# A change to a kernel

A Trainium2 kernel in raw Bass. Each change is traced through the code before it is run; then its result is given, and at the end why.

## The inputs

From the reference program:

~~~python
D_MODEL = 1024
BATCH = 1
SEQ = 256
DEPTH = 1
DEC_BATCH = 8
DEC_SEQ = 1
PAST_LEN = 256
PAGE_SIZE = 128
H_A = 4
DK_A = 128
DV_A = 128
W_A = H_A * DV_A
HGRN_CHUNK = 64
H_B = 4
DK_B = 64
DV_B = 2 * DK_B
QK_B = H_B * 2 * DK_B
W_B = H_B * DV_B
Q_BLOCK = 128
NEG_INF = -1e30
N_EXPERTS = 32
TOP_K = 4
D_FF = D_MODEL
SWIGLU_LIMIT = 7.0
SWIGLU_ALPHA = 1.702
MOE_BLOCK = 128
EPS = 1e-6
IN_SPLITS = (W_A, 2 * W_A, 3 * W_A, 4 * W_A, 4 * W_A + QK_B, 4 * W_A + 2 * QK_B,
             4 * W_A + 2 * QK_B + W_B, 4 * W_A + 2 * QK_B + W_B + D_MODEL)
D_IN = 4 * W_A + 2 * QK_B + W_B + 2 * D_MODEL
kernel_name = 'hgrn2_diffattn_moe_decoder_step'
~~~

The reference program's inputs, by name, type and shape:

~~~text
x_prompt: float32 [1, 256, 1024]
x_sample: float32 [8, 1, 1024]
cache_k: float32 [1, 20, 128, 4, 128]
cache_v: float32 [1, 20, 128, 4, 128]
state_hgrn: float32 [1, 8, 4, 128, 128]
page_table: int32 [8, 2]
c_prompt: float32 [1, 1024]
c_sample: float32 [8, 1024]
w_mod: float32 [1, 1024, 6144]
b_mod: float32 [1, 6144]
g_pre_mix: float32 [1, 1024]
g_post_mix: float32 [1, 1024]
g_pre_ffn: float32 [1, 1024]
g_post_ffn: float32 [1, 1024]
w_in: float32 [1, 1024, 5632]
hgrn_lb: float32 [2, 512]
g_hgrn: float32 [1, 4, 128]
lam_q1: float32 [1, 64]
lam_k1: float32 [1, 64]
lam_q2: float32 [1, 64]
lam_k2: float32 [1, 64]
g_subln: float32 [1, 128]
w_proj_a: float32 [1, 512, 1024]
w_proj_b: float32 [1, 512, 1024]
w_out: float32 [1, 1024, 1024]
w_router: float32 [1, 1024, 32]
b_router: float32 [1, 32]
w_gate_up: float32 [1, 32, 1024, 2048]
b_gate_up: float32 [1, 32, 2048]
w_down: float32 [1, 32, 1024, 1024]
b_down: float32 [1, 32, 1024]
~~~

## The kernel

This version passes the check below. Parts that the changes do not touch are left out, as marked.

~~~python
import math
from contextlib import ExitStack
import numpy as np
import concourse.bass as bass
from concourse import mybir
F32 = mybir.dt.float32
BF16 = mybir.dt.bfloat16
I32 = mybir.dt.int32
U32 = mybir.dt.uint32
ALU = mybir.AluOpType
ACT = mybir.ActivationFunctionType
AX = mybir.AxisListType.X
P = 128
D = 1024
KC = D // P
TP = 256
NS = 8
T = TP + NS
NCH = 3
# ... lines 20 to 23 left out
NHC = TP // CHUNK
# ... lines 25 to 27 left out
E = 32
TOPK = 4
M = 32
MAXB = E + T * TOPK // M + 1
# ... lines 32 to 38 left out
UNIT = 4096
# ... lines 40 to 53 left out
def constants():
    c = np.zeros((P, NCONST), np.float32)
    def put(name, a):
        at, w = CONST[name]
# ... lines 58 to 67 left out
    for h in range(H):
        for lo, q0, n in ((0, 0, 128), (128, 128, 256)):
            dist = (q0 + p)[:, None] - np.arange(n)[None, :]
            bias[:, h, lo:lo + n] = np.where(dist >= 0, -slopes[h] * dist, NEG)
    put("bias", bias.reshape(P, -1))
    put("scan", np.tile((np.arange(T) % CHUNK != 0) & (np.arange(T) < TP), (P, 1)))
# ... lines 74 to 93 left out
for _i, _u in enumerate(IN_ORDER):
# ... lines 95 to 100 left out
UNIT_AT = {u: n for n, u in enumerate(UNITS)}
# ... lines 102 to 108 left out
AUX = {n: i for i, n in enumerate(AUX_ORDER)}
PROJ_ORDER = [n for u in IN_ORDER for n in IN_NAMES[u]]
PROJ = {n: i for i, n in enumerate(PROJ_ORDER)}
NPROJ = len(PROJ_ORDER)
def build(nc, a, o):
    ctx = ExitStack()
    with ctx:
# ... lines 116 to 118 left out
        def S(name):
            if name not in sems:
                sems[name] = ctx.enter_context(nc.semaphore(name))
            return sems[name]
# ... lines 123 to 126 left out
        at = 12 * SLOT
# ... lines 128 to 160 left out
        tab = sb("tab", [1, E + 2], I32)
# ... lines 162 to 166 left out
        PB = [ctx.enter_context(nc.psum_tensor(f"PB{i}", [P, 512], F32)) for i in range(8)]
        def C(name, rows=P):
            at, w = CONST[name]
            return cst[0:rows, at:at + w]
# ... lines 171 to 180 left out
        at = base + 4096 + H * T
# ... lines 182 to 236 left out
        at = 0
        for n, w in (("ssq", 3), ("rs", 3), ("lb", 12), ("omlb", 4), ("lam", 8), ("egl", 16), ("nm", 16),
                     ("l", 16), ("r", 16), ("snm", 1), ("sl", 1), ("sr", 1), ("top", 24), ("idx", 24),
                     ("idf", 24), ("ge", 12), ("gs", 3), ("gr", 3), ("g", 12), ("grel", 12),
                     ("nb", 32), ("incl", 32), ("cmp", 32), ("first", NCH), ("y2", 6), ("vaT", 32), ("vbT", 32),
# ... lines 242 to 245 left out
        def sv(n, lo=0, hi=None, rows=P, r0=0):
            s, w = sm[n]
            return small[r0:rows, s + lo:s + (w if hi is None else hi)]
        mo = {}
# ... lines 250 to 255 left out
        mo["y_part"] = cst[:, CONST["scan"][0] - 64:CONST["scan"][0] + 448]
        mo["eq"] = attf[:, 0:NCH * TOPK * M]
        mo["Pm"] = attf[:, 384:384 + NCH * M]
        mo["PgT"] = attf[:, 480:480 + T]
# ... lines 260 to 279 left out
        x1r = big[:, 3 * UNIT:3 * UNIT + NCH * D].rearrange("p (c d) -> p c d", c=NCH)
        g2r = big[:, 4 * UNIT:4 * UNIT + 2 * D].rearrange("p (s d) -> p s d", s=2)
        outr = big[:, 5 * UNIT:5 * UNIT + NCH * D].rearrange("p (c d) -> p c d", c=NCH)
        out_sq = big[:, 2 * UNIT:2 * UNIT + 512]
        acc_of = {(0, 0): PB[0], (0, 1): PB[1], (1, 0): PB[2], (1, 1): PB[3]}
        GU = PB[4]
        DN, MISC, ACC2 = (PB[5 + ((AUX["pos"] + 1) + i) % 3] for i in range(3))
        def acc(c, half):
            return acc_of[c, half][:, :]
# ... lines 289 to 317 left out
        def _(sp):
# ... lines 319 to 339 left out
            for n, u in enumerate(UNITS):
# ... lines 341 to 348 left out
                elif u[0] == "sc":
                    src = wmod[:, 2 * u[1]:2 * u[1] + 2, D:2 * D]
                    dst = dst.rearrange("p (k n) -> p k n", k=2)
                elif u[0] == "in":
                    src = win[:, :, u[1] * 512 + u[2] * 256:u[1] * 512 + (u[2] + 1) * 256]
                    dst = dst.rearrange("p (k n) -> p k n", k=KC)
                elif u[0] == "pb":
# ... lines 356 to 365 left out
                if u == ("wo", 1):
# ... lines 367 to 369 left out
                    sp.wait_ge(S("out_stored"), 32)
# ... lines 371 to 376 left out
            for n in range(1, 4):
                load_unit(n)
            sp.wait_ge(S("merge_free"), 2 * KC)
            load_unit(7)
            sp.wait_ge(S("wo_half_used"), 1)
            load_unit(4)
            sp.wait_ge(S("yo_full"), 4)
            load_unit(5)
            sp.wait_ge(S("x_spilled"), 32)
            sp.wait_ge(S("x1_half"), 2 * NCH)
            sp.wait_ge(S("aux_full"), AUX["xa1"] + 1)
            load_unit(6)
            sp.wait_ge(S("aux_full"), AUX["rt1"] + 1)
            load_unit(9)
            sp.wait_ge(S("tab_ready"), 1)
            for n in range(NSLOT, NLOAD):
                e, u = (n - NSLOT) // NU, (n - NSLOT) % NU
                if n == NSLOT or u == 0:
                    before = sp.value_load(used_tab[0:1, e:e + 1], min_val=0, max_val=NU * MAXB)
                sp.wait_ge(S("w_used"), before + (u + 1))
                if n < NLOAD - 1:
                    load_unit(n)
                else:
                    src = a["w_down"][0, E - 1, 4 * P:8 * P, :].rearrange("(p r) n -> p (r n)", r=4)
                    for i, (r0, r1) in enumerate(LAST_ROWS):
                        cols = slice(r0 * D, r1 * D)
                        sp.dma_start(unit_slot(n)[:, cols], src[:, cols]).then_inc(S(f"piece{i}_landed"), 16)
            before = sp.value_load(used_tab[0:1, E - 2:E - 1], min_val=0, max_val=NU * MAXB)
            sp.wait_ge(S("w_used"), before + NU)
            sp.dma_start(x1r[:, 0:2, :], x_spill[0:TP, :].rearrange("(c p) d -> p c d", p=P)).then_inc(S("x1_back"), 16)
            sp.dma_start(g2r[:, 0, :], bass.AP(g_rows.tensor, 9 * D, [[0, P], [1, D]])).then_inc(S("g2_loaded"), 16)
            for j in range(4):
# ... lines 409 to 415 stand in the diff
            sp.wait_ge(S("samples_stored"), 64)
        @block.gpsimd
        def _(pool):
            pool.dma_start(pgt[0:1, :], a["page_table"].rearrange("(a b) n -> a (b n)", a=1)).then_inc(S("pg_loaded"), 16)
            pool.dma_start(mod[0:4, 0, :].rearrange("j (s n) -> j s n", s=2),
                           bass.AP(a["b_mod"].tensor, 0, [[256, 4], [D, 2], [1, 256]])).then_inc(S("bmod_loaded"), 16)
            pool.memset(mod[:, 1:3, :], 0.0).then_inc(S("zeroed"), 1)
            pool.wait_ge(S("hT_ready"), KC)
            pool.wait_ge(S("sh1_landed"), 32)
            pool.wait_ge(S("zeroed"), 1)
            for j in range(4):
                src = bass.AP(a["b_mod"].tensor, 2048 + j * 512, [[0, 9], [2048, 2], [1, 512]])
                pool.dma_start(mod[32 * j:32 * j + 9, 1:3, :], src).then_inc(S("bmod_loaded"), 16)
            for i, n in enumerate(("lam_q1", "lam_k1", "lam_q2", "lam_k2")):
                pool.dma_start(lamv[:, i, :], bass.AP(a[n].tensor, 0, [[0, P], [1, 64]])).then_inc(S("lam_loaded"), 16)
            pool.dma_start(bias_f[:, 0:2 * D], a["b_gate_up"][0]).then_inc(S("bias_loaded"), 16)
            for j in range(4):
                g = a["g_post_mix"] if j < 2 else a["g_post_ffn"]
                src = bass.AP(g.tensor, (j % 2) * 512, [[0, 32], [1, 512]])
                pool.dma_start(gpost[32 * j:32 * j + 32, :], src).then_inc(S("gpost_loaded"), 16)
            for j in range(2):
                src = bass.AP(a["g_pre_ffn"].tensor, j * 512, [[0, 32], [1, 512]])
                pool.dma_start(gpre[32 * j:32 * j + 32, :], src).then_inc(S("gpost_loaded"), 16)
            pool.dma_start(wr[:, :, :], a["w_router"][0].rearrange("(k p) e -> p k e", p=P)).then_inc(S("wr_loaded"), 16)
            pool.dma_start(br[:, :], bass.AP(a["b_router"].tensor, 0, [[0, P], [1, E]])).then_inc(S("wr_loaded"), 16)
            st_in = a["state_hgrn"][0].rearrange("b h k v -> h k b v")
            st_out = o[7][0].rearrange("b h k v -> h k b v")
            pool.wait_ge(S("pg_loaded"), 16)
            def pages(b, dst, cache, sem):
                for g in range(NPG):
                    page = pool.value_load(pgt[0:1, b * NPG + g:b * NPG + g + 1], min_val=0,
                                           max_val=a["cache_k"].shape[1] - 1)
# ... lines 448 to 480 left out
            for which, (g, first) in enumerate(((1, 0), (2, 2), (1, 2), (2, 0))):
# ... lines 482 to 491 left out
            for which, parts in ((3, ffn_scale_s), (2, ffn_shift_s)):
                for lo, hi, dst in parts:
                    pool.dma_start(dst, g_rows[which, 1:9, lo:hi]).then_inc(S("ffn_loaded"), 16)
            for which, parts in ((2, ffn_shift), (3, ffn_scale)):
                for lo, hi, dst in parts:
                    pool.dma_start(dst, bass.AP(g_rows.tensor, which * 9 * D + lo, [[0, P], [1, hi - lo]])
                                   ).then_inc(S("ffn_loaded"), 16)
            pool.wait_ge(S("x1_ready"), 1)
            pool.dma_start(x_spill[TP:T, :], x[0:NS, 2, :]).then_inc(S("x_spilled"), 16)
# ... lines 501 to 503 left out
            pool.dma_start(x_spill[P:TP, :], x1_last).then_inc(S("last_spilled"), 16)
# ... lines 505 to 507 left out
            for lo, hi, row in ffn_shift:
                pool.tensor_tensor(xn[:, 1, lo:hi], xn[:, 1, lo:hi], row, ALU.add).then_inc(S("h2_ready"), 1)
# ... lines 510 to 512 left out
            for j in range(4):
                for half in range(2):
                    pool.dma_start(b_down[half][32 * j:32 * j + 32, :], a["b_down"][0, :, half * 512:(half + 1) * 512]
                                   ).then_inc(S("bdown_loaded"), 16)
        @block.tensor
        def _(pe):
# ... lines 519 to 532 left out
            def first_mods(bank, i, kind):
                if i == 0:
                    pe.wait_ge(S("bmod_loaded"), 16)
                    pe.wait_ge(S("cT_ready"), 1)
                    for j in range(4):
                        pe.matmul(bank[32 * j:32 * j + 32, 0:256], ident[0:4, j:j + 1].to_broadcast([4, 32]),
                                  mod[0:4, 0, kind * 256:(kind + 1) * 256], start=True, stop=False,
                                  tile_position=(0, 32 * j))
# ... lines 541 to 562 left out
            def first_unit_shift():
                bank = begin("r4")
                pe.wait_ge(S("SH1p_ready"), 1)
                for half in range(2):
                    w = unit("in", FIRST, half)
                    for k in range(KC):
                        j = k % 4
                        mm = pe.matmul(bank[32 * j:32 * j + 32, half * 256:(half + 1) * 256], SH1p[:, k, :],
# ... lines 571 to 588 left out
            def mods_after(u, half):
                for _ in range(MODS_AFTER[2 * IN_ORDER.index(u) + half]):
# ... lines 591 to 602 left out
            def in_T(u, *between):
                for j, name in enumerate(IN_NAMES[u]):
# ... lines 605 to 621 left out
            def in_tok(u, *between):
                names = IN_NAMES[u]
                banks = [proj_bank(n) for n in names]
                for half in range(2):
                    w = unit("in", u, half)
                    for c in range(2):
                        for k in range(KC):
                            mm = pe.matmul(banks[c][:, half * 256:(half + 1) * 256], hT[:, k, c * P:(c + 1) * P],
                                           w[:, k * 256:(k + 1) * 256], start=(k == 0), stop=(k == KC - 1))
                        if half:
                            mm.then_inc(S("proj_full"), 1)
                        for step in between[3 * half + c]:
                            step[0](*step[1:])
                    for k in range(KC):
                        j = k % 4
                        mm = pe.matmul(banks[2][32 * j:32 * j + 32, half * 256:(half + 1) * 256], hT[:, k, T - 32:T],
                                       w[:, k * 256:(k + 1) * 256], start=(k < 4), stop=(k >= 4))
                    mm.then_inc(S("proj_full" if half else "tok_half"), 1)
                    mods_after(u, half)
                    for step in between[3 * half + 2]:
# ... lines 642 to 684 left out
            def rows_from(name, src, cols, n):
# ... lines 686 to 689 left out
                for h in range(H):
                    mm = tr(bank[0:n, h * P:(h + 1) * P], src[:, h, cols])
# ... lines 692 to 697 left out
            def sample_rows(name):
                bank = begin(name)
                pe.wait_ge(S("proj_free" if name == "vas" else "kk_ready"), PROJ["vas"] + 1 if name == "vas" else 1)
                for h in range(H):
                    out = bank[32 * h:32 * h + NS, 0:P]
                    if name == "vas":
                        mm = pe.matmul(out, C("selt"), tok[:, h * P:(h + 1) * P], start=True, stop=True,
                                       tile_position=(0, 32 * h))
                    else:
                        mm = pe.matmul(out, KK[:, h, TP:T], ident, start=True, stop=True, tile_position=(0, 32 * h))
# ... lines 708 to 714 left out
            def outer(pair, b):
# ... lines 716 to 718 left out
                for i in range(2):
                    r = 32 * (2 * pair + i)
                    full(pe.matmul(banks[i][:, :], tok[r:r + NS, 0:P], vm[r:r + NS, 4 * b:4 * b + 4, :],
                                   start=True, stop=True, tile_position=(r, 0)))
# ... lines 723 to 815 left out
            in_tok(6, [(rows_from, "qs", QT, slice(TP, T), NS)],
                   [(rows_from, "tok0", KT_, slice(0, P), P)],
                   [(rows_from, "tok1", KT_, slice(P, 2 * P), P)],
                   [(rows_from, "toks", KT_, slice(TP, T), NS)],
# ... lines 820 to 866 left out
            def out_rows(c, i, lo=0, hi=KC):
                for s in range(lo, hi):
# ... lines 869 to 872 left out
            def x1_T(c, first, *names):
                n = rows_of[c]
                for i, name in enumerate(names):
# ... lines 876 to 910 left out
            for c in range(2):
                for half in range(2):
                    zero(acc(c, half), 512)
# ... lines 914 to 923 left out
            mm.then_inc(S("totals_full"), 1)
            def down_biases():
                pe.wait_ge(S("bdown_loaded"), 16 * 8)
                pe.wait_ge(S("gate_T_ready"), 1)
                for c in range(2):
                    for half in range(2):
                        for j in range(4):
                            rows = slice(32 * j, 32 * j + 32)
                            pe.matmul(acc(c, half)[rows, :], gate_T[rows, c * E:(c + 1) * E], b_down[half][rows, :],
                                      start=False, stop=False, tile_position=(32 * j, 32 * j))
                for j in range(4):
                    rows = slice(32 * j, 32 * j + 32)
                    pe.matmul(ACC2[rows, 0:256], gate_T[rows, 2 * E:3 * E],
                              b_down[j // 2][rows, (j % 2) * 256:(j % 2 + 1) * 256],
                              start=False, stop=False, tile_position=(32 * j, 32 * j))
# ... lines 939 to 947 left out
            def scatter_prompt(last, chunks=(0, 1)):
                for c in chunks:
                    for half in range(2):
                        rows = slice(64 * half + 32 * c, 64 * half + 32 * c + 32)
                        mm = pe.matmul(acc(c, half), mo["PgT"][rows, c * P:(c + 1) * P], mo["y"][rows, :],
                                       start=False, stop=last, tile_position=(64 * half + 32 * c, 0))
                return mm
            def scatter_samples(last):
                for j in range(4):
                    rows = slice(32 * j, 32 * j + 32)
                    mm = pe.matmul(ACC2[32 * j:32 * j + NS, 0:256], mo["PgT"][rows, TP:T],
                                   mo["y"][rows, (j % 2) * 256:(j % 2 + 1) * 256], start=False, stop=last,
                                   tile_position=(32 * j, 32 * j))
                mm.then_inc(S("scattered"), 1)
            def gates_T():
                for c in range(NCH):
                    n = rows_of[c]
                    for j in range(4):
                        mm = pe.matmul(GU[32 * j:32 * j + 32, c * P:c * P + n], mo["Pg"][0:n, c * M:(c + 1) * M],
                                       ident[0:n, 0:n], start=True, stop=True, tile_position=(0, 32 * j))
# ... lines 968 to 983 left out
            def rest(e, b):
# ... lines 985 to 994 left out
                    for u in range(2):
# ... lines 996 to 999 left out
                        for r in range(4):
                            if in_pieces:
                                for i, (r0, _r1) in enumerate(LAST_ROWS):
                                    if r == r0:
                                        pe.wait_ge(S(f"piece{i}_landed"), 16 * (len(UNITS[i::4]) + 1))
                            for half in range(2):
                                j = 2 * half + r % 2
                                mm = pe.matmul(DN[32 * j:32 * j + 32, :], mo["actT"][:, (4 * u + r) * M:(4 * u + r + 1) * M],
                                               w[:, r * D + half * 512:r * D + (half + 1) * 512],
                                               start=(u == 0 and r < 2), stop=(u == 1 and r >= 2))
                        mm.then_inc(S("w_used"), 1)
            pe.wait_ge(S("P_ready"), 1)
            pe.wait_ge(S("h2_ready"), NCH + 2)
            gather()
            pe.wait_ge(S("aux_free"), AUX["rt1"] + 1)
            zero(ACC2, 256)
            pe.wait_ge(S("sel_ready"), 1)
            pe.wait_ge(S("totals_read"), 1)
            blocks_of_first = pe.alloc_register("blocks_of_first")
            pe.reg_mov(blocks_of_first, 1)
            for e in range(E):
                if e == 2:
                    down_biases()
                if e == 0:
                    with pe.Fori(0, blocks_of_first) as b:
                        gate_up(e, b)
                        pe.wait_ge(S("tab_ready"), 1)
                        pe.reg_load(blocks_of_first, tab[0:1, 1:2])
                        rest(e, b)
                    continue
                first = pe.value_load(tab[0:1, e:e + 1], min_val=0, max_val=MAXB)
                last = pe.value_load(tab[0:1, e + 1:e + 2], min_val=1, max_val=MAXB)
                with pe.Fori(first, last) as b:
                    gate_up(e, b)
                    rest(e, b)
            nblocks = pe.value_load(tab[0:1, E:E + 1], min_val=1, max_val=MAXB)
# ... lines 1036 to 1054 stand in the diff
        @block.scalar
        def _(act):
            chain = {}
            def do(ins, sem="act_link"):
                chain[sem] = chain.get(sem, 0) + 1
                ins.then_inc(S(sem), 1)
                act.wait_ge(S(sem), chain[sem])
            for dst, src in ((vrows[VG1:VG1 + 8, :], a["g_pre_mix"].rearrange("a (k p) -> (a k) p", p=P)),
                             (vrows[VG2:VG2 + 8, :], a["g_pre_ffn"].rearrange("a (k p) -> (a k) p", p=P)),
                             (vrows[VLB:VLB + 8, :], a["hgrn_lb"].rearrange("a (k p) -> (a k) p", p=P)),
                             (vrows[VGA:VGA + 4, :], a["g_hgrn"][0]),
                             (vrows[VGB:VGB + 1, :], a["g_subln"])):
                act.dma_start(dst, src).then_inc(S("small_loaded"), 16)
            act.dma_start(x[0:NS, 2, :], a["x_sample"][:, 0, :]).then_inc(S("x_loaded"), 16)
            act.wait_ge(S("vt_ready"), 1)
            do(act.activation(VTs[:, 0:72], VT[:, 0:72], ACT.Sigmoid), "csig_ready")
            act.wait_ge(S("ssq_zero"), 1)
            do(act.activation(sv("sl"), eps[:, :], ACT.Sqrt))
            act.wait_ge(S("x_loaded"), 32)
            for c in (0, 2):
                n = rows_of[c]
                do(act.activation(hTf[0:n, 0:D], x[0:n, c, :], ACT.Square,
                                  accum_out=sv("ssq", c, c + 1, n)))
            act.wait_ge(S("ssq_zero"), 2)
            do(act.activation(sv("rs"), sv("ssq"), ACT.Sqrt, scale=1.0 / D, bias=eps[:, :]), "rms_ready")
            act.wait_ge(S("xn_ready"), 1)
            do(act.activation(xn[0:NS, 2, :], x[0:NS, 2, :], ACT.Copy, scale=sv("rs", 2, 3, NS)), "xn_ready")
            for k in range(KC):
                act.wait_ge(S("aux_full"), AUX[f"xt{k}"] + 1)
                act.wait_ge(S("aux_free"), AUX[f"xt{k}"])
                do(act.activation(hT[:, k, :], aux(f"xt{k}")[:, 0:T], ACT.Copy))
                act.nop().then_inc(S("aux_free"), 1)
# ... lines 1087 to 1094 left out
            def prompt_exp(h, m):
                i = 2 * h + m
                act.wait_ge(S("s_ready"), i + 1)
                for q, (lo, hi) in enumerate(((0, P), (P, 3 * P))):
                    c = 2 * i + q
                    s = att[h % 2][:, m, lo:hi]
                    do(act.activation(s, s, ACT.Exp, bias=sv("nm", c, c + 1), accum_out=sv("l", c, c + 1)), "p_ready")
# ... lines 1102 to 1117 left out
            act.dma_start(o[3][0, 0].rearrange("(c p) h n -> p c (h n)", p=P), vb[:, :, :]).then_inc(S("out_stored"), 16)
# ... lines 1119 to 1127 left out
            act.dma_start(o[6][0, :, 0].rearrange("b h n -> b (h n)"), vbs[:, :]).then_inc(S("out_stored"), 16)
# ... lines 1129 to 1132 left out
            for j, (h, m) in enumerate(((1, 0), (1, 1), (2, 0), (2, 1))):
# ... lines 1134 to 1146 left out
            do(act.activation(LN[:, :, 0:TP], LN[:, :, 0:TP], ACT.Exp))
            do(act.activation(sv("egl").rearrange("p (h c) -> p h c", h=H),
                              GC[:, :, CHUNK - 1:TP:CHUNK], ACT.Exp), "egl_ready")
# ... lines 1150 to 1152 left out
            do(act.activation(sP, sP, ACT.Exp, bias=sv("snm", rows=64), accum_out=sv("sl", rows=64)), "sp_ready")
# ... lines 1154 to 1157 left out
            for j in range(KC):
                if j == 3:
                    act.wait_ge(S("ob_ready"), 1)
                    do(act.activation(KDf, OBf, ACT.Square), "sqb_ready")
# ... lines 1162 to 1167 left out
            do(act.activation(ETf, OAf, ACT.Square), "sqa_ready")
# ... lines 1169 to 1175 left out
            def y_square(c, i):
# ... lines 1177 to 1183 left out
                do(act.activation(squares[0:n, :], src[0:n, :], ACT.Square,
                                  accum_out=sv("y2", 2 * c + i, 2 * c + i + 1, n)), "squares_ready")
# ... lines 1186 to 1188 left out
                                  aux(name)[:, :].rearrange("p (k t) -> p k t", k=4), ACT.Copy), f"x1T{c}_copied")
                act.nop().then_inc(S("aux_free"), 1)
            act.wait_ge(S("rows_stored"), 144)
            for step, c in enumerate(CHUNKS):
                n = rows_of[c]
                if c == 1:
                    act.wait_ge(S("aux_free"), AUX["xa0"])
                    for i in range(2):
                        x1T_copy(0, i, f"xa{i}")
                y_square(c, 0)
                y_square(c, 1)
                act.wait_ge(S("squares_summed"), 2 * step + 1)
                do(act.activation(sv("rs", c, c + 1, n), sv("rs", c, c + 1, n), ACT.Sqrt, scale=1.0 / D,
                                  bias=eps[0:n, :]), "roots_ready")
                for i in range(2):
                    act.wait_ge(S("x1_half"), 2 * step + i + 1)
                    cols = slice(i * 512, (i + 1) * 512)
                    do(act.activation(squares[0:n, :], x1_of(c)[0:n, cols], ACT.Square,
                                      accum_out=sv("s2", 2 * c + i, 2 * c + i + 1, n)), "squares_ready")
                if c == 1:
                    act.wait_ge(S("aux_free"), AUX["xb0"])
                    for i in range(2):
                        x1T_copy(1, i, f"xb{i}")
                act.wait_ge(S("squares_summed"), 2 * step + 2)
                do(act.activation(sv("rs2", c, c + 1, n), sv("rs2", c, c + 1, n), ACT.Sqrt, scale=1.0 / D,
                                  bias=eps[0:n, :]), "roots_ready")
            for step, c in enumerate(CHUNKS):
                n = rows_of[c]
                act.wait_ge(S("top_ready"), step + 1)
                do(act.activation(sv("ge", 4 * c, 4 * c + 4, n), sv("top", 8 * c, 8 * c + 4, n), ACT.Exp,
                                  bias=sv("gr", c, c + 1, n), accum_out=sv("gs", c, c + 1, n)), "ge_ready")
# ... lines 1220 to 1259 stand in the diff
            for h in range(2):
                act.wait_ge(S(f"s0_{h}_stored"), 32)
        @block.vector
        def _(dve):
            chain = {}
            def do(ins, sem="dve_link"):
                chain[sem] = chain.get(sem, 0) + 1
                ins.then_inc(S(sem), 1)
                dve.wait_ge(S(sem), chain[sem])
            def bank(name):
                dve.wait_ge(S("aux_full"), AUX[name] + 1)
                return aux(name)
            def ts(out, in_, s1, s2, op0, op1=None, sem="dve_link"):
                do(dve.tensor_scalar(out, in_, s1, s2, op0, op1) if op1 is not None
                   else dve.tensor_scalar(out, in_, s1, None, op0), sem)
            def tt(out, x0, x1, op, sem="dve_link"):
                do(dve.tensor_tensor(out, x0, x1, op), sem)
            def stt(out, x0, s, x1, op0, op1, sem="dve_link"):
                do(dve.scalar_tensor_tensor(out, x0, s, x1, op0, op1), sem)
            def copy(out, in_, sem="dve_link"):
                do(dve.tensor_copy(out, in_), sem)
            do(dve.memset(small[:, :], 0.0))
            do(dve.memset(eps[:, :], EPS), "ssq_zero")
            do(dve.memset(cT[:, :, :], 0.0))
            do(dve.memset(SH1p[:, :, :], 0.0))
            do(dve.memset(sv("g"), -1.0))
            copy(VT[:, 0:NV], bank("vt")[:, 0:NV])
            dve.nop().then_inc(S("aux_free"), 1)
            dve.nop().then_inc(S("vt_ready"), 1)
            l0, l1 = VT[:, VLB:VLB + 4], VT[:, VLB + 4:VLB + 8]
            tt(sv("lb", 0, 4), l0, l1, ALU.max)
# ... lines 1291 to 1300 left out
            do(dve.reciprocal(sv("rs"), sv("rs")), "xn_ready")
            for c in range(2):
                ts(xn[:, c, :], x[:, c, :], sv("rs", c, c + 1), None, ALU.mult)
            dve.nop().then_inc(S("xn_ready"), 1)
            def mod_rows(g):
# ... lines 1306 to 1312 left out
                else:
                    tt(mod[64:128, g, :], mod[64:128, g, :], gpost[64:128, :], ALU.mult)
                    stt(mod[0:64, g, :], mod[0:64, g, :], 1.0, gpre[:, :], ALU.add, ALU.mult)
                dve.nop().then_inc(S("mod_free"), 1)
            def scale_cols(A, b4, kind, gains):
                src = b4.rearrange("p (q j r) -> p j q r", q=4, j=4)[:, 2 * kind:2 * kind + 2, :, 0:9]
                for j in range(2):
                    g = VT[:, gains + 4 * j:gains + 4 * j + 4].unsqueeze(2).to_broadcast([P, 4, 9])
                    stt(A[:, 4 * j:4 * j + 4, :], src[:, j], 1.0, g, ALU.add, ALU.mult)
# ... lines 1322 to 1332 left out
            for q in range(2):
                g = VT[:, VG1 + q:VG1 + 8:2].unsqueeze(2).to_broadcast([P, 4, 9])
                stt(A1[:, q:KC:2, :], src[:, q], 1.0, g, ALU.add, ALU.mult)
            dve.wait_ge(S("aux_free"), AUX["mt0"])
            free()
            tt(hT[:, :, TP:T], hT[:, :, TP:T], A1[:, :, 1:9], ALU.mult)
            for k in range(KC):
                ts(hT[:, k, 0:TP], hT[:, k, 0:TP], A1[:, k, 0:1], None, ALU.mult, sem="hT_ready")
            dve.wait_ge(S("lbe_ready"), 1)
            tt(sv("lb", 0, 4), sv("lb", 4, 8), sv("lb", 8, 12), ALU.add)
            do(dve.reciprocal(sv("lb", 0, 4), sv("lb", 0, 4)))
# ... lines 1344 to 1354 left out
            tt(hT[:, :, TP:T], hT[:, :, TP:T], SH1[:, :, 1:9], ALU.add)
            for k in range(KC):
                ts(hT[:, k, 0:TP], hT[:, k, 0:TP], SH1[:, k, 0:1], None, ALU.add, sem="hT_ready")
# ... lines 1358 to 1362 left out
            for j in range(H):
                ts(QT[:, j, 0:TP], QT[:, j, 0:TP], b4_cols[:, j, 0:1], None, ALU.add)
            tt(QT[:, :, TP:T], QT[:, :, TP:T], b4_cols[:, :, 1:9], ALU.add, "q_shifted")
# ... lines 1366 to 1372 left out
            for i in range(2):
                cols = slice(i * D, (i + 1) * D)
                for part in range(3):
                    copy(biases[32 * part:32 * part + 32, cols], bias_f[:, cols])
                    if part < 2:
                        copy(bias_t, biases[32 * part:32 * part + 32, cols])
                        tt(bias_f[:, cols], bias_f[:, cols], bias_t, ALU.subtract)
            def rows_out(name, dst, ready=None):
                copy(dst, bank(name)[0:dst.shape[0], 0:dst.shape[1]])
                free()
                if ready:
                    dve.nop().then_inc(S(ready), 1)
# ... lines 1385 to 1391 left out
            def biased(h, m):
# ... lines 1393 to 1398 left out
                for q, (lo, hi) in enumerate(((0, P), (P, 3 * P))):
                    do(dve.tensor_reduce(sv("nm", 2 * i + q, 2 * i + q + 1), s[:, m, lo:hi], AX, ALU.max, negate=True))
                dve.nop().then_inc(S("s_ready"), 1)
            def difference(h):
                s = att[h % 2]
                dve.wait_ge(S("p_ready"), 4 * h + 4)
                do(dve.reciprocal(sv("r", 4 * h, 4 * h + 4), sv("l", 4 * h, 4 * h + 4)))
                ts(sv("r", 4 * h + 2, 4 * h + 4), sv("r", 4 * h + 2, 4 * h + 4), sv("lam", 4, 5), None, ALU.mult)
                for q, (lo, hi) in enumerate(((0, P), (P, 3 * P))):
                    r0, r1 = sv("r", 4 * h + q, 4 * h + q + 1), sv("r", 4 * h + 2 + q, 4 * h + 3 + q)
                    ts(s[:, 0, lo:hi], s[:, 0, lo:hi], r0, None, ALU.mult)
                    stt(pr(h)[:, lo:hi], s[:, 1, lo:hi], r1, s[:, 0, lo:hi], ALU.mult, ALU.add)
# ... lines 1411 to 1414 left out
            def out_b(h):
                copy(OB[:, h, 0:TP], bank(f"ob{h}")[:, 0:TP])
                free()
            def out_a(h):
                copy(OA[:, h, 0:TP], bank(f"oa{h}")[:, 0:TP])
# ... lines 1420 to 1460 left out
            for h in range(H):
                last = GC[:, h, CHUNK - 1:TP:CHUNK].unsqueeze(2).to_broadcast([P, NHC, CHUNK])
                tt(LN[:, h, 0:TP].rearrange("p (c t) -> p c t", c=NHC), last,
                   GC[:, h, 0:TP].rearrange("p (c t) -> p c t", c=NHC), ALU.subtract)
# ... lines 1465 to 1467 left out
            tt(AQ[:, :, 0:TP], AQ[:, :, 0:TP], ET[:, :, 0:TP], ALU.mult)
# ... lines 1469 to 1473 left out
            tt(self_prod, QT[:, :, TP:T].rearrange("p h b -> p b h"), KT_[:, :, TP:T].rearrange("p h b -> p b h"), ALU.mult)
# ... lines 1475 to 1480 left out
            do(dve.tensor_reduce(sv("snm", rows=64), sP, AX, ALU.max, negate=True))
            dve.nop().then_inc(S("ss_ready"), 1)
            dve.wait_ge(S("egl_ready"), 1)
            tt(LN[:, :, 0:TP], LN[:, :, 0:TP], KK[:, :, 0:TP], ALU.mult)
# ... lines 1485 to 1489 left out
            do(dve.reciprocal(sv("sr", rows=64), sv("sl", rows=64)))
            lamc = C("lamc", 64)
            stt(sv("coef", rows=64), lamc[:, 1:2], sv("lam", 4, 5, 64), lamc[:, 0:1], ALU.mult, ALU.add)
            tt(sv("sr", rows=64), sv("sr", rows=64), sv("coef", rows=64), ALU.mult)
            ts(sC, C("pair", 64), sv("sr", rows=64), None, ALU.mult)
# ... lines 1495 to 1509 left out
            def chunk_state(c):
                b = bank(f"kv{c}")
                for h in range(H):
# ... lines 1513 to 1515 left out
                    else:
                        i = h * NHC + c
                        stt(SA[:, c, h, :], SA[:, c - 1, h, :], sv("egl", i, i + 1), kv, ALU.mult, ALU.add)
# ... lines 1519 to 1523 left out
            def sample_states(pair, b2):
                for h in range(2 * pair, 2 * pair + 2):
                    dve.wait_ge(S(f"s0_{h % 2}_loaded"), 16 * (pair + 1))
                    b = bank(f"ou{h}{b2}")
                    for i in range(4):
                        s = 4 * b2 + i
                        stt(S0[:, h % 2, s, :], S0[:, h % 2, s, :], FG[:, h, TP + s:TP + s + 1],
# ... lines 1531 to 1534 left out
            def head_sum(branch, msf):
                for i in range(3):
                    cols = slice(i * 352, (i + 1) * 352)
                    ts(msf[:, cols], bank(f"n{branch}{i}")[:, 0:352], 1.0 / DV, None, ALU.mult)
                    free()
                dve.nop().then_inc(S("ms_ready"), 1)
            def head_norm(branch, OT, ms, msf):
# ... lines 1542 to 1544 left out
                else:
                    for h in range(H):
                        stt(OT[:, h, :], OT[:, h, :], sv("gsl"), ms[:, h, :], ALU.mult, ALU.mult)
# ... lines 1548 to 1560 left out
            tt(OB[:, :, TP:T], sv("vbT").rearrange("p (h b) -> p h b", h=H),
# ... lines 1562 to 1565 left out
            copy(own_queries, AQ[:, :, TP:T].rearrange("p h b -> p b h"), "spread_ready")
# ... lines 1567 to 1569 left out
            tt(OB[:, :, TP:T], OB[:, :, TP:T], bank("sv")[:, 0:H * NS].rearrange("p (h b) -> p h b", h=H), ALU.add)
# ... lines 1571 to 1585 left out
            copy(OA[:, :, TP:T], b[:, 0:H * NS].rearrange("p (h b) -> p h b", h=H))
# ... lines 1587 to 1592 left out
            for h in range(H):
                stt(OA[:, h, :], OA[:, h, :], VT[:, VGA + h:VGA + h + 1], agT[:, h, :], ALU.mult, ALU.mult)
# ... lines 1595 to 1612 left out
            def y_gain(c, i):
# ... lines 1614 to 1616 left out
                cols = slice(i * 512, (i + 1) * 512)
                src = bank(f"ys{i}") if c == 2 else PB[2 * c + i]
                tt(xn[0:n, c, cols], src[0:n, :], G[0:n, c // 2, cols], ALU.mult)
                if c == 2:
                    free()
            def sum_y(c):
                n = rows_of[c]
                dve.wait_ge(S("squares_ready"), 4 * CHUNKS.index(c) + 2)
                tt(sv("rs", c, c + 1, n), sv("y2", 2 * c, 2 * c + 1, n), sv("y2", 2 * c + 1, 2 * c + 2, n), ALU.add,
                   "squares_summed")
            def residual(c):
                n = rows_of[c]
                dve.wait_ge(S("roots_ready"), 2 * CHUNKS.index(c) + 1)
                do(dve.reciprocal(sv("rs", c, c + 1, n), sv("rs", c, c + 1, n)))
                for i in range(2):
                    cols = slice(i * 512, (i + 1) * 512)
                    stt(x1_of(c)[0:n, cols], xn[0:n, c, cols], sv("rs", c, c + 1, n), x[0:n, c, cols], ALU.mult, ALU.add,
# ... lines 1634 to 1640 left out
            def scale2(c):
                n = rows_of[c]
                dve.wait_ge(S("roots_ready"), 2 * CHUNKS.index(c) + 2)
                do(dve.reciprocal(sv("rs2", c, c + 1, n), sv("rs2", c, c + 1, n)))
            def h2_rows(c):
                n = rows_of[c]
                dve.wait_ge(S("ffn_loaded"), 16 * 7)
                for lo, hi, row in ffn_scale_s if c == 2 else ffn_scale:
                    stt(xn[0:n, c, lo:hi], x[0:n, c, lo:hi], sv("rs2", c, c + 1, n), row, ALU.mult, ALU.mult)
                for lo, hi, row in ffn_shift_s if c == 2 else ffn_shift:
                    tt(xn[0:n, c, lo:hi], xn[0:n, c, lo:hi], row, ALU.add)
                dve.nop().then_inc(S("h2_ready"), 1)
            def read_logits(c):
                n = rows_of[c]
                at = E if c == 2 else 0
                stt(lg[0:n, c, :], bank(f"rt{c}")[0:n, 0:E], sv("rs2", c, c + 1, n), sv("lcon", at, at + E, n),
# ... lines 1657 to 1685 left out
            tt(hT[:, :, TP:T], bank("xs")[:, 0:KC * NS].rearrange("p (k b) -> p k b", k=KC), A2[:, :, 1:9], ALU.mult)
# ... lines 1687 to 1702 left out
            for lo, hi, row in ffn_scale:
                stt(xn[:, 1, lo:hi], x1_last[:, lo:hi], sv("rs2", 1, 2), row, ALU.mult, ALU.mult)
# ... lines 1705 to 1717 left out
            stt(sv("first"), pos[:, :, 0], 1.0, mask[:, :, 0], ALU.add, ALU.mult)
# ... lines 1719 to 1721 left out
            dve.wait_ge(S("totals_full"), 1)
            tt(over, GU[:, 0:E].unsqueeze(2).to_broadcast([P, E, 9]),
               C("steps").unsqueeze(1).to_broadcast([P, E, 9]), ALU.is_gt, "totals_read")
            do(dve.memset(mo["PgT"], 0.0), "pgT_ready")
# ... lines 1726 to 1729 left out
            do(dve.memset(tab[0:1, :], 0))
            copy(tab[0:1, 1:E + 1], sv("incl", rows=1))
            ts(tab[0:1, E + 1:E + 2], sv("incl", E - 1, E, rows=1), -1.0, None, ALU.add)
            ts(used_tab[0:1, :], sv("incl", rows=1), -1.0, float(NU), ALU.add, ALU.mult)
# ... lines 1734 to 1739 left out
            stt(place, sv("cmp").unsqueeze(1).to_broadcast([P, NCH, E]), float(M), pos, ALU.mult, ALU.add)
# ... lines 1741 to 1746 left out
            for step, c in enumerate(CHUNKS):
                n = rows_of[c]
                dve.wait_ge(S("ge_ready"), step + 1)
                do(dve.reciprocal(sv("gs", c, c + 1, n), sv("gs", c, c + 1, n)))
# ... lines 1751 to 1759 left out
            nblocks = dve.value_load(tab[0:1, E:E + 1], min_val=1, max_val=MAXB)
            before_last = dve.value_load(tab[0:1, E + 1:E + 2], min_val=1, max_val=MAXB)
            def expert_block(b):
# ... lines 1763 to 1769 left out
                dve.tensor_reduce(P3, eq_sum, AX, ALU.add).then_inc(S("P_ready"), 1)
                dve.wait_ge(S("gates_turned"), b + 1)
                dve.tensor_reduce(Pg3, eqG_sum, AX, ALU.add).then_inc(S("pg_ready"), 1)
                dve.wait_ge(S("w_used"), b * NU + 4)
                dve.tensor_scalar(mo["lin"], GU[64:128, :], 1.0 + LIMIT, 1.0 - LIMIT, ALU.min, ALU.max
                                  ).then_inc(S("lin_ready"), 1)
                dve.wait_ge(S("lin_ready"), b + 1)
                dve.wait_ge(S("sig_ready"), b + 1)
                dve.scalar_tensor_tensor(mo["lin"], GU[0:64, :], LIMIT, mo["lin"], ALU.min, ALU.mult
                                         ).then_inc(S("gu_free"), 1)
                dve.wait_ge(S("gu_free"), b + 1)
                for h in range(2):
                    cols = slice(h * 256, (h + 1) * 256)
                    mm = dve.scalar_tensor_tensor(act_rows[64 * h:64 * h + 64, :], mo["sig"][:, cols], SIG_MAX,
                                                  mo["lin"][:, cols], ALU.min, ALU.mult)
                mm.then_inc(S("act_ready"), 1)
                dve.wait_ge(S("act_ready"), b + 1)
                dve.transpose(mo["actT"].rearrange("p (k m) -> p k m", m=M),
                              act_rows.rearrange("p (u i r) -> p u r i", u=2, r=4)).then_inc(S("actT_ready"), 1)
                dve.wait_ge(S("gathered"), b + 2)
                dve.transpose(mo["xT"], MISC[:, 0:256]).then_inc(S("xT_ready"), 1)
            with dve.Fori(0, before_last) as b:
                expert_block(b)
                dve.wait_ge(S("y_copied"), b + 1)
                for j in range(4):
                    rows, other = slice(32 * j, 32 * j + 32), slice(32 * (j ^ 1), 32 * (j ^ 1) + 32)
                    mm = dve.tensor_tensor(mo["y"][rows, :], DN[rows, :], mo["y_part"][other, :], ALU.add)
                mm.then_inc(S("y_ready"), 1)
            expert_block(before_last)
            dve.wait_ge(S("x1_back"), 80)
            dve.wait_ge(S("g2_loaded"), 80)
            def gained(c, half):
# ... lines 1802 to 1828 stand in the diff
        "w_router", "b_router", "w_gate_up", "b_gate_up", "w_down", "b_down"]
_OUTS = [(1, TP, D), (NS, 1, D), (1, 1, TP, H, DV), (1, 1, TP, H, DV), (1, 1, H, P, DV),
         (1, NS, 1, H, DV), (1, NS, 1, H, DV), (1, NS, H, P, DV)]
def kernel(**inputs):
    import concourse.bacc as bacc
    from concourse.bass_utils import run_bass_kernel_spmd
    nc = bacc.Bacc("TRN2", target_bir_lowering=False, num_devices=1)
    arrays, aps = {}, {}
    given = {n: np.ascontiguousarray(inputs[n]) for n in _INS}
    given["consts"] = constants()
    for name, v in given.items():
        arrays[f"in_{name}"] = v
        aps[name] = nc.dram_tensor(f"in_{name}", v.shape, mybir.dt.from_np(v.dtype), kind="ExternalInput").ap()
    outs = [nc.dram_tensor(f"out_{i}", s, F32, kind="ExternalOutput").ap() for i, s in enumerate(_OUTS)]
    build(nc, aps, outs)
    r = run_bass_kernel_spmd(nc, [arrays], core_ids=[0])
    return tuple(r.results[0][f"out_{i}"] for i in range(len(_OUTS)))
~~~

## The check

Each version is built for the chip and then run in the instruction-level simulator with its race detector on. The run must end, and the outputs must be finite and agree with the reference within bounds. A version can fail by a data race, a semaphore race, a deadlock, NaN or inf, wrong values, a read of memory that it has not written, or a refusal by the build. The simulator fills memory that was never written with NaN and refuses most reads of bytes that still belong to an earlier tile.

## Change 1, to the kernel above

~~~diff
--- before.py
+++ after.py
@@ -409,7 +409,7 @@
                 cols = slice(j * 256, (j + 1) * 256)
                 sp.dma_start(x1r[32 * j:32 * j + NS, 2, 0:256], x_spill[TP:T, cols]).then_inc(S("x1_back"), 16)
                 sp.dma_start(g2r[32 * j:32 * j + NS, 1, 0:256], g_rows[1, 1:9, cols]).then_inc(S("g2_loaded"), 16)
-            for j in range(2):
+            for j in range(4):
                 sp.wait_ge(S("final_ready"), 3)
                 sp.dma_start(o[1][:, 0, j * 256:(j + 1) * 256], outr[32 * j:32 * j + NS, 2, 0:256]
                              ).then_inc(S("samples_stored"), 16)
@@ -1036,19 +1036,19 @@
             pe.wait_ge(S("pgT_ready"), nblocks + 1)
             pe.wait_ge(S("y_copied"), nblocks)
             pe.matmul(GU[0:32, 0:P], C("onehot_e"), ident, start=True, stop=True)
+            for i, (j, c) in enumerate(((0, 0), (2, 0), (1, 1), (3, 1), (1, 0), (3, 0), (0, 1), (2, 1))):
+                rows = slice(32 * j, 32 * j + 32)
+                mm = pe.matmul(acc(c, j // 2), mo["PgT"][rows, c * P:(c + 1) * P], mo["y_part"][rows, :],
+                               start=False, stop=i >= 4, tile_position=(32 * j, 0))
+                if i == 5 or i == 7:
+                    mm.then_inc(S("scattered"), 1)
             for j in range(4):
                 rows = slice(64 * (j // 2), 64 * (j // 2) + 64)
                 mm = pe.matmul(ACC2[32 * j:32 * j + NS, 0:256], mo["PgT"][rows, TP:T],
                                mo["y_part"][rows, (j % 2) * 256:(j % 2 + 1) * 256], start=False, stop=True,
                                tile_position=(64 * (j // 2), 32 * j))
             mm.then_inc(S("scattered"), 1)
-            for c in range(2):
-                for half in range(2):
-                    rows = slice(64 * half, 64 * half + 64)
-                    mm = pe.matmul(acc(c, half), mo["PgT"][rows, c * P:(c + 1) * P], mo["y_part"][rows, :],
-                                   start=False, stop=True, tile_position=(64 * half, 0))
-                mm.then_inc(S("scattered"), 1)
-            pe.wait_ge(S("m2_ready"), 1)
+            pe.wait_ge(S("m2_ready"), 5)
             for j in range(4):
                 mm = pe.matmul(GU[32 * j:32 * j + 32, 0:1], C("onehot_e"), sv("y2", 4, 5), start=True, stop=True)
             mm.then_inc(S("samples_summed"), 1)
@@ -1220,40 +1220,50 @@
             act.wait_ge(S("last_spilled"), 16)
             act.wait_ge(S("tab_ready"), 1)
             nblocks = act.value_load(tab[0:1, E:E + 1], min_val=1, max_val=MAXB)
-            with act.Fori(0, nblocks) as b:
+            before_last = act.value_load(tab[0:1, E + 1:E + 2], min_val=1, max_val=MAXB)
+            def gated(b):
                 act.wait_ge(S("w_used"), b * NU + 4)
                 act.activation(mo["sig"], GU[0:64, :], ACT.Sigmoid, scale=ALPHA).then_inc(S("sig_ready"), 1)
                 act.wait_ge(S("gates_turned"), b + 2)
                 act.activation(mo["PgT"], GU[:, 0:T], ACT.Copy).then_inc(S("pgT_ready"), 1)
+            def parts(b):
                 act.wait_ge(S("w_used"), b * NU + NU)
                 act.wait_ge(S("y_ready"), b + 1)
                 act.activation(mo["y_part"], DN[:, :], ACT.Copy).then_inc(S("y_copied"), 1)
+            with act.Fori(0, before_last) as b:
+                gated(b)
+                parts(b)
+            gated(before_last)
             do(act.activation(sv("sl"), eps[:, :], ACT.Sqrt))
-            act.wait_ge(S("scattered"), nblocks + 1)
-            do(act.activation(out_sq[:, 0:256], ACC2[:, 0:256], ACT.Square, accum_out=sv("y2", 4, 5)), "m2_ready")
-            for c in range(2):
-                act.wait_ge(S("scattered"), nblocks + 2 + c)
-                for half in range(2):
-                    if half:
-                        act.wait_ge(S("gain_read"), 2 * c + 2)
-                    do(act.activation(out_sq, acc(c, half), ACT.Square,
-                                      accum_out=sv("y2", 2 * c + half, 2 * c + half + 1)), "m2_ready")
+            parts(before_last)
+            def block_squares(c, half):
+                do(act.activation(out_sq, acc(c, half), ACT.Square,
+                                  accum_out=sv("y2", 2 * c + half, 2 * c + half + 1)), "m2_ready")
             def root(c):
                 act.wait_ge(S("m2_summed"), c + 1)
                 do(act.activation(sv("rs", c, c + 1), sv("ssq", c, c + 1), ACT.Sqrt, scale=1.0 / D,
                                   bias=eps[:, :]), "mrms_ready")
+            act.wait_ge(S("scattered"), nblocks + 1)
+            block_squares(0, 0)
+            act.wait_ge(S("gain_read"), 1)
+            block_squares(0, 1)
+            act.wait_ge(S("scattered"), nblocks + 2)
+            block_squares(1, 0)
             root(0)
+            act.wait_ge(S("gain_read"), 3)
+            block_squares(1, 1)
+            act.wait_ge(S("scattered"), nblocks + 3)
+            do(act.activation(out_sq[:, 0:256], ACC2[:, 0:256], ACT.Square, accum_out=sv("y2", 4, 5)), "m2_ready")
+            root(1)
             act.wait_ge(S("samples_summed"), 1)
             do(act.activation(sv("rs", 2, 3), GU[:, 0:1], ACT.Sqrt, scale=1.0 / D, bias=eps[:, :]), "mrms_ready")
-            root(1)
-            for c in range(2):
-                act.wait_ge(S("final_ready"), c + 1)
-                act.dma_start(o[0][0, c * P:(c + 1) * P, :], outr[:, c, :]).then_inc(S("out_stored"), 16)
-            act.wait_ge(S("final_ready"), 3)
-            for j in range(2, 4):
-                act.dma_start(o[1][:, 0, j * 256:(j + 1) * 256], outr[32 * j:32 * j + NS, 2, 0:256]
-                              ).then_inc(S("samples_stored"), 16)
-            act.wait_ge(S("out_stored"), 16 * 4)
+            act.wait_ge(S("final_ready"), 1)
+            act.dma_start(o[0][0, 0:P, :], outr[:, 0, :]).then_inc(S("out_stored"), 16)
+            for half, ready in ((0, 2), (1, 4)):
+                act.wait_ge(S("final_ready"), ready)
+                cols = slice(half * 512, (half + 1) * 512)
+                act.dma_start(o[0][0, P:TP, cols], outr[:, 1, cols]).then_inc(S("out_stored"), 16)
+            act.wait_ge(S("out_stored"), 16 * 5)
             act.wait_ge(S("samples_stored"), 16 * 4)
             act.wait_ge(S("tok_stored"), 16 * 3)
             act.wait_ge(S("st_stored"), 16)
@@ -1802,27 +1812,30 @@
                 cols = slice(half * 512, (half + 1) * 512)
                 tt(outr[:, c, cols], acc(c, half), g2r[:, 0, cols], ALU.mult, "gain_read")
             def summed(c):
-                dve.wait_ge(S("m2_ready"), 2 * c + 3)
+                dve.wait_ge(S("m2_ready"), 2 * c + 2)
                 tt(sv("ssq", c, c + 1), sv("y2", 2 * c, 2 * c + 1), sv("y2", 2 * c + 1, 2 * c + 2), ALU.add,
                    "m2_summed")
-            def finished(c):
+            def inverted(c):
+                dve.wait_ge(S("mrms_ready"), c + 1)
                 do(dve.reciprocal(sv("rs", c, c + 1), sv("rs", c, c + 1)))
-                stt(outr[:, c, :], outr[:, c, :], sv("rs", c, c + 1), x1r[:, c, :], ALU.mult, ALU.add, "final_ready")
-            dve.wait_ge(S("m2_ready"), 1)
-            tt(outr[:, 2, 0:256], ACC2[:, 0:256], g2r[:, 1, 0:256], ALU.mult, "gain_read")
+            def finished(c, lo, hi):
+                stt(outr[:, c, lo:hi], outr[:, c, lo:hi], sv("rs", c, c + 1), x1r[:, c, lo:hi], ALU.mult, ALU.add,
+                    "final_ready")
             for c in range(2):
-                dve.wait_ge(S("scattered"), nblocks + 2 + c)
+                dve.wait_ge(S("scattered"), nblocks + 1 + c)
                 gained(c, 1)
-                dve.wait_ge(S("m2_ready"), 2 * c + 2)
+                dve.wait_ge(S("m2_ready"), 2 * c + 1)
                 gained(c, 0)
                 summed(c)
-            dve.wait_ge(S("mrms_ready"), 1)
-            finished(0)
-            dve.wait_ge(S("mrms_ready"), 2)
-            do(dve.reciprocal(sv("rs", 2, 3), sv("rs", 2, 3)))
-            dve.wait_ge(S("mrms_ready"), 3)
-            finished(1)
+            inverted(0)
+            finished(0, 0, D)
+            dve.wait_ge(S("m2_ready"), 5)
+            tt(outr[:, 2, 0:256], ACC2[:, 0:256], g2r[:, 1, 0:256], ALU.mult, "gain_read")
+            inverted(1)
+            finished(1, 0, 512)
+            inverted(2)
             stt(outr[:, 2, 0:256], outr[:, 2, 0:256], sv("rs", 2, 3), x1r[:, 2, 0:256], ALU.mult, ALU.add, "final_ready")
+            finished(1, 512, D)
 _INS = ["x_prompt", "x_sample", "cache_k", "cache_v", "state_hgrn", "page_table", "c_prompt", "c_sample",
         "w_mod", "b_mod", "g_pre_mix", "g_post_mix", "g_pre_ffn", "g_post_ffn", "w_in", "hgrn_lb", "g_hgrn",
         "lam_q1", "lam_k1", "lam_q2", "lam_k2", "g_subln", "w_proj_a", "w_proj_b", "w_out",
~~~

### Trace

1. The diff, hunk by hunk.
- SP: sample stores of `o[1]` go from 2 to 4, all behind `final_ready` 3, on `samples_stored`.
- PE: the last scatter into `acc(c, j // 2)` (PB0 to PB3) becomes eight matmuls of 32 rows, `tile_position=(32 * j, 0)`, placed before the `ACC2` scatter. `scattered` rises at i = 5, i = 7 and after `ACC2`. The `m2_ready` wait goes from 1 to 5.
- ACT: the last block is peeled out of `Fori`, with the Sqrt on `sv("sl")` moved between `gated` and `parts`. Squares, roots and stores are reordered. `out_stored` is awaited at 80.
- DVE: new thresholds on `scattered`, `m2_ready`, `mrms_ready`; `finished(1)` is split in halves; `final_ready` gets four increments.

2. PE scatter, run by hand. Bank is PB[2c + j // 2]; row tile is 32j.
- i0 (0,0): PB0, row 0. i1 (2,0): PB1, row 64. i2 (1,1): PB2, row 32. i3 (3,1): PB3, row 96.
- i4 (1,0): PB0, row 32. i5 (3,0): PB1, row 96. i6 (0,1): PB2, row 0. i7 (2,1): PB3, row 64.

Values: PB0 gets rows 0:32 and 32:64 with columns 0:128 of `PgT`, PB1 rows 64:128, PB2 rows 0:64 with columns 128:256, PB3 rows 64:128. The sums equal the old contraction over 64 rows. Operands start at partition 32j, matching the tile position; the output is [128, 512] fp32, one bank.

3. Do two row tiles write one bank with nothing between them? Each output `acc(c, half)` is `acc_of[c, half][:, :]`, all 128 partitions, so all four quadrants. PB0 is written by i0 from row tile 0 and by i4 from row tile 32. Between them stand i1, i2, i3 and no `pe.wait_ge`; i0 to i4 carry no increment at all. The same holds for PB1 (64 and 96), PB2 (32 and 0), PB3 (96 and 64).

The Trainium skill, "PSUM — Partial Sum Buffer", states that different row tiles cannot access one PSUM bank at the same time, that software must synchronise them, and that two such writes in one tiling mode into one bank and quadrant raise the collision error. All eight matmuls are 32 rows by 128 columns, one tiling mode.

4. Does program order close it? The Trainium skill, "TensorE: Matmul & The Clock Gate", states that matmuls start and end in program order, but also that matmuls in distinct row groups run concurrently, starting about 4 ns apart. Order of starts and ends does not make i4 start after i0 ends. A possible separation is reuse of a row group: i4 uses row 32 after i2 did, and i2 ends after i0. If i4 cannot begin before i2 ends, i0 is finished too. For PB1, i5 follows i3 on row 96 and i3 follows i1, the same chain. For PB2, i6 follows i0 on row 0, which precedes i2; i4 follows i2 on row 32, but that holds back i6 only through start order. That two matmuls on one row group are fully serial, the Trainium skill does not say; it describes the drain of one overlapping the fill of the next. No semaphore orders any of the four pairs, so the suspicion stands. The old code wrote each bank once in this group, so these pairs are new.

5. `scattered` counts. The old thresholds `nblocks + 1..3` put the base at `nblocks`; the number of increments here is still three. Now +1 is i5 (PB0, PB1 done, by in-order completion), +2 is i7 (PB2, PB3), +3 is `ACC2`. ACT waits +1 before `block_squares(0, 0)`, +2 before `(1, 0)`, +3 before the `ACC2` square. DVE waits `nblocks + 1 + c`. Each read follows its last writer.

6. ACT and DVE on the same banks. `m2_ready`: 1 = (0,0), 2 = (0,1), 3 = (1,0), 4 = (1,1), 5 = `ACC2`. `gain_read`: 1 = gained(0,1), 2 = gained(0,0), 3 = gained(1,1), 4 = gained(1,0), 5 = `ACC2`.
- PB0: ACT first; DVE after `m2_ready` 1. PB1: DVE first; ACT after `gain_read` 1.
- PB2: ACT first; DVE after `m2_ready` 3. PB3: DVE first; ACT after `gain_read` 3.
- `ACC2`: DVE after `m2_ready` 5.

`summed(c)` waits 2c + 2, that is 2 and 4, the second square of each chunk. Every bank has one engine at a time.

7. Can the waits cycle? DVE: gained(0,1), wait m2 1, gained(0,0), wait m2 2, `m2_summed` 1, wait scattered +2, gained(1,1), wait m2 3, wait m2 4. ACT: m2 1, `gain_read` 1, m2 2, m2 3, `root(0)` needs `m2_summed` 1 (available after m2 2), `gain_read` 3 needs only scattered +2 and summed(0), then m2 4, m2 5, `root(1)` needs `m2_summed` 2 (after m2 4). PE waits m2 5, then raises `samples_summed`; ACT gives `mrms_ready` 3. `mrms_ready` is 1, 2, 3 for c = 0, 1, 2, matching `inverted(c)` at c + 1. The graph is acyclic.

8. `GU`: PE writes `GU[.., 0:1]` after m2 5, which follows ACT's last `PgT` copy through `pgT_ready`; ACT reads it after `samples_summed` 1. `sv("y2", 4, 5)` is written by the m2 5 square before PE reads it.

9. Stores. `final_ready`: 1 = chunk 0, 2 = chunk 1 columns 0:512, 3 = samples, 4 = chunk 1 columns 512:1024. ACT waits 1, 2, 4; SP waits 3. The store of `outr[:, 1, 0:512]` overlaps in time only DVE writes to `outr[:, 2]` and `outr[:, 1, 512:1024]`, disjoint bytes. `out_stored`: two earlier stores (32, the value SP waits for) plus three = 80 = 16 * 5, the full count. `samples_stored`: four from SP = 64, awaited at 64 by SP and ACT.

10. The peeled ACT block. `tab[E + 1]` is written as `incl[E-1] - 1`, so `before_last = nblocks - 1` and the thresholds of `gated` and `parts` equal the old last trip. The load follows `tab_ready` 1. `do` chain counts are untouched, since `gated` and `parts` do not use `do`. The Sqrt writes `sv("sl")`, and `parts` touches `DN` and `y_part` only.

11. Weighing. Counts, values and cross-engine orders close in steps 2 and 5 to 10. What remains is step 3: four banks each take two writes from different row tiles with no wait between, on every schedule. The interleaving by four may separate them in time, and whether the detector accepts that spacing is not visible in the printed lines. The forecast is a PSUM bank conflict, first between i0 and i4 on PB0.

Verdict before the run: it fails with a data race (chance of passing: 42 in 100).

### Result

The version failed with a data race.

~~~text
PsumBankConflict: PSUM bank conflict (core 0): PE WRITE(PB0) and the earlier PE WRITE(PB0) both use PSUM bank 0, partitions 0-31, and nothing orders them: the earlier instruction is PE instruction #5032 and engine PE is only synchronized with PE instructions through #5030. PSUM collision: two Tensor Engine matmuls from different row tiles (stationary operands at SBUF partitions 0 and 32, tiling mode 32x128) write the same PSUM bank quadrant (partitions 0-127 and 0-127) without ordering. The PE array runs different row tiles of one tiling mode concurrently; on trn2 this is NRT error 1004 (PSUM_COLLISION) at 4 or more fp32 columns per matmul and silently wrong sums at 1-2 columns.
Prior Instruction I-7238 :  PE Matmult out=[dt.float32@PB0_set:[[512, 128], [1, 512]]] in=[dt.float32@cst_set+2090:[[2719, 32], [1, 512]], dt.float32@att_set+480:[[768, 32], [1, 128]]] start_tensor_calc=False stop_tensor_calc=False tile_size=(32, 128) tile_position=(0, 0) 
Current Instruction I-7242 :  PE Matmult out=[dt.float32@PB0_set:[[512, 128], [1, 512]]] in=[dt.float32@cst_set+89098:[[2719, 32], [1, 512]], dt.float32@att_set+25056:[[768, 32], [1, 128]]] start_tensor_calc=False stop_tensor_calc=True tile_size=(32, 128) tile_position=(32, 0) 
Prior Instruction Traceback:
  File 
~~~

## Trying a fix

Step 3 found it: I-7238 and I-7242 are i0 and i4, PB0 from row tiles 0 and 32; #5032 lies beyond the #5030 that PE is synchronised through. One wait before i4 mends PB1 to PB3 too; `samples_summed` carries it, as a new semaphore name was refused.

~~~diff
--- before.py
+++ after.py
@@ -1041,4 +1041,7 @@
                 mm = pe.matmul(acc(c, j // 2), mo["PgT"][rows, c * P:(c + 1) * P], mo["y_part"][rows, :],
                                start=False, stop=i >= 4, tile_position=(32 * j, 0))
+                if i == 3:
+                    mm.then_inc(S("samples_summed"), 1)
+                    pe.wait_ge(S("samples_summed"), 1)
                 if i == 5 or i == 7:
                     mm.then_inc(S("scattered"), 1)
@@ -1256,5 +1259,5 @@
             do(act.activation(out_sq[:, 0:256], ACC2[:, 0:256], ACT.Square, accum_out=sv("y2", 4, 5)), "m2_ready")
             root(1)
-            act.wait_ge(S("samples_summed"), 1)
+            act.wait_ge(S("samples_summed"), 2)
             do(act.activation(sv("rs", 2, 3), GU[:, 0:1], ACT.Sqrt, scale=1.0 / D, bias=eps[:, :]), "mrms_ready")
             act.wait_ge(S("final_ready"), 1)
~~~

Matmuls complete in program order, so the increment on i3 covers i0 to i3 before i4 issues. `samples_summed` becomes 1 at i3 and 2 at the final sums; PE waits for 1, ACT for 2. The second increment follows the PE wait, so it cannot fill its count. No semaphore is added and `scattered` keeps its counts. The risks are a use of `samples_summed` in a left-out line, which is unlikely, and a hidden fault in the reordered tail. Chance of passing: 90 in 100.

The patched version passed the check.

The run confirms that one completion wait between i3 and i4 clears the report on PB0, that none follows on PB1 to PB3, and that the reordered tail passes; the patched version was not run on a chip. The patch cures the fault and gives up the overlap of i0 to i3 with i4 to i7. "a new semaphore name was refused" rests on no printed run. That `samples_summed` has no use in left-out lines was a guess, which the pass supports.

## Why change 1 failed

The rule is stated by the message and by the Trainium skill, "PSUM — Partial Sum Buffer": different row tiles of one tiling mode must not write one bank and quadrant unless software orders them. The kernel before the change wrote each bank once in this group, and `scatter_prompt` gives each bank one row tile.

On a chip an overlap at 512 columns gives error 1004; whether the spacing of four matmuls avoids the overlap is not run.

The trace in hindsight. Step 3 decided it, from the bank and row-tile table of step 2; step 11 named the reported pair, i0 and i4 on PB0. The result settles the doubt of step 11: the detector does not accept spacing by four matmuls or reuse of a row group as ordering. The chip-side doubt of step 4 stays open (not run). Step 5 inferred the base `nblocks` of `scattered` from old thresholds, and step 9 the earlier 32 of `out_stored` from existing waits; both rest partly on left-out lines, and the patched version keeps those thresholds and passes.

To carry over. When a matmul's contraction is split into smaller row tiles or such matmuls are reordered, tabulate bank, quadrants and row tile for each one. Any two that share a bank and quadrant from different row tiles of one tiling mode must be ordered by completion, for example by a semaphore increment on the earlier matmul or on one issued after it, and a PE wait before the later one. One such wait can serve several pairs. PE program order alone does not separate them.
